# A change to a kernel

A Trainium2 kernel in raw Bass. Each change is traced through the code before it is run; then its result is given, and at the end why.

## The inputs

From the reference program:

~~~python
D_MODEL = 2048
BATCH = 1
SEQ = 256
DEPTH = 1
MIX_WIDTH = D_MODEL
GROUP_WIDTH = MIX_WIDTH // 4
HEAD_DIM = 128
N_HEADS_PER_MIXER = GROUP_WIDTH // HEAD_DIM
CHUNK = 128
SHORT_CONV = 3
CONFORMER_CONV = 31
POOL_WINDOWS = (2, 4, 8, 16)
POOL_GROUP = GROUP_WIDTH // len(POOL_WINDOWS)
D_FF = ((8 * D_MODEL // 3 + 255) // 256) * 256
PLE_DIM = 256
EPS = 1e-6
A_COLS = 2 * GROUP_WIDTH
B_COLS = 3 * GROUP_WIDTH
C_COLS = 2 * GROUP_WIDTH
D_COLS = GROUP_WIDTH
IN_COLS = A_COLS + B_COLS + C_COLS + D_COLS
N_MIXERS = 4
N_SWA = (DEPTH + 3) // N_MIXERS
N_RWKV = (DEPTH + 2) // N_MIXERS
N_MLSTM = (DEPTH + 1) // N_MIXERS
N_FOX = DEPTH // N_MIXERS
SWA_HEAD_DIM = 64
SWA_HEADS = D_MODEL // SWA_HEAD_DIM
SWA_KV_HEADS = SWA_HEADS // 8
SWA_GROUP = SWA_HEADS // SWA_KV_HEADS
SWA_WIDTH = SWA_HEADS * SWA_HEAD_DIM
SWA_KV_WIDTH = SWA_KV_HEADS * SWA_HEAD_DIM
SWA_IN = 2 * SWA_WIDTH + 2 * SWA_KV_WIDTH
SWA_WINDOW = 128
SWA_BLOCK = 128
REL_BUCKETS = 32
RWKV_N_MIX = 6
def setup_inputs(seed=0):
    out = dict(first_inputs(seed))
    for name, value in second_inputs(seed + 1).items():
        if name != "x":
            out[name + "_2"] = value
    return out
def setup_inputs(seed=0):
    import zlib
    import numpy as np
    out = dict(_drawn_inputs(seed))
    spreads = {}
    factors = {'sgu_ln_g': 5.931,
     'sgu_ln_b': 8.0,
     'sgu_b': 4.144,
     'cf_conv_b': 4.358,
     'cf_ln_g': 3.477,
     'cf_ln_b': 8.0,
     'norm_ple_g': 7.846,
     'rel_bias_2': 2.821,
     'swa_norm_2': 4.48,
     'swa_q_gain_2': 8.0,
     'swa_k_gain_2': 8.0,
     'swa_sinks_2': 32.509}
    for name, (base, spread) in spreads.items():
        noise = np.random.default_rng([zlib.crc32(name.encode()), seed]).standard_normal(out[name].shape)
        drawn = base * np.exp(spread * noise) if base else spread * noise
        out[name] = __import__('jax').numpy.asarray(drawn.astype(out[name].dtype))
    for name, factor in factors.items():
        out[name] = (out[name] * factor).astype(out[name].dtype)
    return out
~~~

## The kernel

This version passes the check below. Parts that the changes do not touch are left out, as marked.

~~~python
import numpy as np
from contextlib import ExitStack
import concourse.bass as bass
import concourse.mybir as mybir
F32 = mybir.dt.float32
F32R = mybir.dt.float32r
ALU = mybir.AluOpType
ACT = mybir.ActivationFunctionType
AX = mybir.AxisListType.X
P = 128
D = 2048
S = 256
T = S // P
CW = 512
NG = D // CW
KT = D // P
CK = 2
EPS = 1e-6
RAW = 8
SPL = 4
TAPS = 31
WINDOWS = (2, 4, 8, 16)
HD = 64
HG = 8
MASKED = -1e30
IN_ORDER = (6, 5, 2, 4, 3, 7, 1, 0)
U_G, U_A, U_H, U_CG, U_BG, U_D, U_V, U_U = range(8)
OUT_ROWS = (4, 6, 12, 14, 0, 2, 8, 10)
SWA_ORDER = (4, 0, 1, 2, 3, 5, 6, 7, 8)
UNITS = [(8, e) for e in "adadaaaa"]
UNITS += [(1, "a")] * 4
UNITS += [(8, "d")] * 4
FFN_UNIT = len(UNITS)
# ... lines 34 to 37 left out
PLE_UNIT = len(UNITS)
UNITS += [(8, "a")] * 4
SWA_UNIT = len(UNITS)
UNITS += [(8, "a")] * 9
SO_UNIT = len(UNITS)
UNITS += [(8, "d")] * 4
START = [sum(n for n, _ in UNITS[:u]) for u in range(len(UNITS) + 1)]
PROJ_UNIT, OUT_UNIT = 8, 12
WOVEN = [(0, c) for c in range(6)] + [(1, c) for c in range(6)] + [(0, 6), (0, 7), (1, 6), (1, 7)]
DOWN = WOVEN + [(d, c) for d in (2, 3) for c in range(8)]
TAIL = [(0, c) for c in range(4)] + [(1, c) for c in range(4)] + [(0, 4), (0, 5), (1, 4), (1, 5)]
TAIL += [(d, c) for d in (2, 3) for c in range(6)]
LAST_CHUNK = {u: START[u + 1] for u in range(len(UNITS))}
# ... lines 51 to 55 left out
HALVES = "d" + "xx" * 4 + "d" + "dx" + "aa" + "aa" + "dd" + "aa" + "xx" + "dd" + "aa" + "xx"
H_MIX, H_X, H_VEC, H_INIT, H_HC, H_SC, H_BG, H_PZ, H_PO, H_CB, H_CN, H_OA = 0, 1, 9, 10, 12, 14, 16, 18, 20, 22, 24, 26
H_SWA = len(HALVES)
HALVES += "xx"
H_Q, H_PV = {}, {}
# ... lines 61 to 69 left out
T_FFN, T_HID, T_PLE, T_SWA, T_K, T_OG = 0, 4, 15, 19, 22, 23
def low_count(n):
    return n + 1 - (n >= T_K)
ROUNDS = ((0, 0, 8, 1), (1, 0, 4, 2), (1, 4, 4, 2))
ATT = START[SWA_UNIT]
POOL_LOW = [ATT + 26 + 8 * g + i for g in range(4) for i in (0, 3, 6)]
BUSY = (35, 40, 47, 56, 57, 60, 61, 62, 63)
class Lap:
    def __init__(self, oct=0, a=0, d=0, h=0, turns=0):
        self.oct, self.a, self.d, self.h, self.turns = oct, a, d, h, turns
    @classmethod
    def at(cls, r, j=0):
        return cls(12 * r + 2 * j, 4 * r + j, 8 * r + j, 0, 4 * r + j)
ONCE = Lap()
# ... lines 84 to 96 left out
def pool_counts():
    return np.array([[min(t + 1, w) for w in WINDOWS for t in range(16)]], np.float32)
def build(nc, x, p, norm_mix_g, w_in, sgu_ln_g, sgu_ln_b, sgu_w, sgu_b, sc_conv_w, cf_conv_w,
# ... lines 100 to 102 left out
    def rows(w):
        return w.rearrange("l (k p) n -> p (l k) n", p=P)
# ... lines 105 to 108 left out
    parked = nc.dram_tensor("parked", (P, 1024), F32, kind="Internal").ap()
    parked_p = [nc.dram_tensor(f"parked_p{i}", (P, 1024), F32, kind="Internal").ap() for i in range(4)]
    with ExitStack() as ctx:
        def sb(name, shape, dt=F32):
            return ctx.enter_context(nc.sbuf_tensor(name, shape, dt))
        def bank(name):
            return ctx.enter_context(nc.psum_tensor(name, [P, 512], F32))
        def sem(name):
            return ctx.enter_context(nc.semaphore(name))
# ... lines 118 to 120 left out
        with ExitStack() as first:
            yh, yl = (first.enter_context(nc.sbuf_tensor(n, [P, KT, S], F32R)) for n in ("yh", "yl"))
        with ExitStack() as second:
            third_bias = second.enter_context(nc.sbuf_tensor("third_bias", [P, D], F32))
            prob = [second.enter_context(nc.sbuf_tensor(f"prob{i}", [P, 1024], F32)) for i in range(2)]
            other_bias = second.enter_context(nc.sbuf_tensor("other_bias", [P, D], F32))
            prob += [second.enter_context(nc.sbuf_tensor(f"prob{i}", [P, 1024], F32)) for i in range(2, 4)]
# ... lines 128 to 133 left out
        def tok(i):
            return tile[i][:].rearrange("p (t n) -> p t n", t=T)
        def feat(i):
            return tile[i][:].rearrange("p (k n) -> p k n", k=4)
# ... lines 138 to 162 left out
        V_MIX, V_FFN, V_PLE, V_FIN, V_SWA = 0, 16, 32, 48, 64
        V_CB, V_LG, V_LB, V_SC, V_PS, V_SB, V_Q, V_K = 80, 84, 88, 92, 104, 108, 112, 113
        R_X, R_SGU, R_CONF, R_FFN, R_PLE, R_FIN, R_SWA, R_K, R_Q = range(9)
# ... lines 166 to 210 left out
        blocks_done = sem("blocks_done")
        turned = sem("turned")
        low_by_pool = sem("low_by_pool")
        p_blocks = sem("p_blocks")
        p_out = [sem(f"p_out{i}") for i in range(4)]
        p_in = [sem(f"p_in{i}") for i in range(4)]
        blocks_out = sem("blocks_out")
# ... lines 218 to 220 left out
        def wait_left(eng, u, lap=ONCE):
            e = UNITS[u][1]
            n = sum(1 for _, o in UNITS[:u + 1] if o == e)
            eng.wait_ge(left[e], n + (lap.a if e == "a" else lap.d))
        def wait_unit(eng, u, lap=ONCE):
            eng.wait_ge(used, LAST_CHUNK[u] + 8 * lap.oct)
        def wait_low(eng, s, lap=ONCE):
            if s in POOL_LOW:
                eng.wait_ge(low_by_pool, POOL_LOW.index(s) + 1)
            else:
                eng.wait_ge(lo_ready, s + 1 - sum(1 for i in POOL_LOW if i < s) + 8 * lap.oct)
        def taker(h):
            return "a" if HALVES[h] == "a" else "d"
        def wait_half_left(eng, h, lap=ONCE):
            n = sum(1 for i in range(h + 1) if taker(i) == taker(h))
            eng.wait_ge(tp_left[taker(h)], n + (lap.h if taker(h) == "d" else 0))
        def wait_half(eng, h, lap=ONCE):
            eng.wait_ge(tp_ready, h + 1 + lap.h)
        def hi_count(h):
            return sum(1 for i in range(h + 1) if HALVES[i] == "x")
        def bank_of(h):
            return (sp if h in (H_X + 2, H_X + 3, H_X + 6, H_X + 7) else tp)[h % 2]
        def before(h):
            if h in (H_MIX, H_X, H_X + 2, H_X + 3):
                return None
            return h - 4 if H_X + 4 <= h <= H_X + 9 else h - 2
        def half_tile(h):
            return bank_of(h)[:].rearrange("p (k n) -> p k n", k=2)
# ... lines 249 to 269 left out
        def turn_buffers(n):
            if n < T_PLE:
                return tile[2][:], tile[3][:]
            if n < T_K:
                i = 2 * ((n - T_PLE) % 2)
                return tile[2 + i][:], tile[3 + i][:]
            if n == T_K:
                return wide[:, 0, 1024:], wide[:, 0, 1024:]
            i = (n - T_OG) % 2
            return tile[(5, 3)[i]][:], tile[(5, 3)[i]][:]
        def bias_of(g):
            return (big, other_bias, third_bias)[g % 3][:].rearrange("p (h n) -> p h n", h=HG)
        out_t = wide[:].rearrange("p t n -> p (t n)").rearrange("p (k n) -> p k n", k=KT)
        def turned_tile(n):
            return turn_buffers(n)[1].rearrange("p (q k t n) -> p k t q n", q=4, k=4, t=T)
        def quarters(dst):
            return dst.rearrange("p k (t q n) -> p k t q n", t=T, q=4)
        def conv_operands(lag, f):
            col = 4 * (TAPS - 1 - lag) + f
            return feat(0)[:, f, 0:S - lag], cw[:, col:col + 1], vec[:, V_CB + f:V_CB + f + 1]
        block = ctx.enter_context(nc.Block())
        @block.sync
        def _(sp_):
            def load(s, view, k, col, lap=ONCE):
                if s >= RAW:
                    wait_low(sp_, s - RAW, lap)
                sp_.dma_start(w_raw[:, s % RAW], view[:, bass.ds(k, CK), bass.ds(col, CW)]).then_inc(
                    raw_in[s % RAW], 16)
            def move(n, lap=ONCE, freed=None):
                if freed is not None:
                    sp_.wait_ge(turned, 64 * n)
                    sp_.wait_ge(turned_lo, low_count(freed))
                put(n, lap)
                fetch(n, lap)
            def put(n, lap=ONCE):
                sp_.wait_ge(blocks_done, n + 1 + lap.turns)
                sp_.dma_start(parked[:, :], turn_buffers(n)[0]).then_inc(blocks_out, 16)
            def from_quarters(dst, scratch, landed):
                blocks = scratch.rearrange("(q j) (r m) -> r j q m", q=4, r=4)
                for r in range(4):
                    sp_.dma_start(dst[32 * r:32 * (r + 1)].rearrange("p (q m) -> p q m", q=4), blocks[r]).then_inc(landed, 16)
            def fetch(n, lap=ONCE):
                sp_.wait_ge(blocks_out, 16 * (n + 1) + 16 * lap.turns)
                from_quarters(turn_buffers(n)[1], parked, turned)
            def put_probs(n):
                sp_.wait_ge(p_blocks, n + 1)
                sp_.dma_start(parked_p[n % 4][:, :], prob[n % 4][:]).then_inc(p_out[n % 4], 16)
            def fetch_probs(n):
                sp_.wait_ge(p_out[n % 4], 16 * (n // 4 + 1))
                from_quarters(prob[n % 4], parked_p[n % 4], p_in[n % 4])
            for c in range(8):
                cols = slice(S * c, S * (c + 1))
                sp_.dma_start(resid[:, :, cols], x_v[:, :, cols]).then_inc(x_in[c], 16)
                load(c, win_v, CK * c, CW * IN_ORDER[0])
            for dst, src in small_loads:
                sp_.dma_start(dst, src).then_inc(params_in, 16)
            for u in range(1, 8):
                for c in range(8):
                    load(START[u] + c, win_v, CK * c, CW * IN_ORDER[u])
            for j in range(NG):
                load(START[PROJ_UNIT + j], wpp_v, 0, CW * j)
            for j in range(NG):
                for c in range(8):
                    load(START[OUT_UNIT + j] + c, wout_v, OUT_ROWS[c], CW * j)
                    if j >= 2 and c == 4:
                        move(T_FFN + j - 2)
            def load_pair(s, col, lap=ONCE, n=None):
                for c in range(8):
                    load(s + c, wg_v, CK * c, col, lap)
                for c in range(8):
                    load(s + 8 + c, wu_v, CK * c, col, lap)
                    if n is not None and c == 5:
                        move(n, lap)
            for n, (i, c) in enumerate(WOVEN):
                load(START[FFN_UNIT] + n, (wg_v, wu_v)[i], CK * c, 0)
                if n in (4, 12):
                    move(T_FFN + 2 + n // 8)
            with sp_.Fori(0, 2) as r:
                with sp_.Fori(0, 3) as j:
                    load_pair(START[FFN_UNIT + 2], (r * 4 + j) * CW + CW, Lap.at(r, j), T_HID)
                for n, (d, c) in enumerate(DOWN):
                    load(START[FFN_UNIT + 8] + n, wd_v, r * KT + CK * c, CW * d, Lap.at(r))
                    if n == 12:
                        move(T_HID + 3, Lap.at(r))
                load_pair(START[FFN_UNIT + 12], r * (4 * CW) + 4 * CW, Lap.at(r))
            base = FFN_UNIT + 26
            with sp_.Fori(0, 2) as j:
                load_pair(START[base], j * CW + 9 * CW, Lap(oct=2 * j, turns=j), T_HID + 8)
            for n, (d, c) in enumerate(TAIL):
                load(START[base + 4] + n, wd_v, 2 * KT + CK * c, CW * d)
                if n == 12:
                    move(T_HID + 10)
                if n == 22:
                    move(T_PLE)
            for n, (j, c) in enumerate(DOWN):
                load(START[PLE_UNIT] + n, wpg_v, CK * c, CW * j)
                if n == 0:
                    move(T_PLE + 1, freed=T_PLE - 1)
                if n == 6:
                    move(T_PLE + 2, freed=T_PLE)
                if n == 12:
                    move(T_PLE + 3, freed=T_PLE + 1)
                if n == 26:
                    move(T_SWA, freed=T_PLE + 2)
                if n == 28:
                    move(T_SWA + 1, freed=T_PLE + 3)
            for j, col in enumerate(SWA_ORDER):
                for c in range(8):
                    load(START[SWA_UNIT + j] + c, swi_v, CK * c, CW * col)
                    if (j, c) == (0, 4):
                        move(T_SWA + 2, freed=T_SWA)
                    if (j, c) == (3, 2):
                        put(T_K)
                    if (j, c) == (3, 4):
                        fetch(T_K)
                    if c == 0 and j >= 6:
                        fetch_probs(3 * (j - 6) + 2)
                    if c == 0 and j == 8:
                        fetch(T_OG)
                    if c == 1 and 5 <= j <= 8:
                        fetch_probs(3 * (j - 5))
                    if c == 2 and 5 <= j <= 8:
                        put_probs(3 * (j - 5) + 1)
                    if c == 4 and 5 <= j <= 8:
                        fetch_probs(3 * (j - 5) + 1)
                    if c == 6 and 5 <= j <= 8:
                        put_probs(3 * (j - 5) + 2)
                    if c == 6 and j >= 7:
                        put(T_OG + j - 7)
                    if c == 7 and 4 <= j <= 7:
                        put_probs(3 * (j - 4))
            for n, (d, c) in enumerate(DOWN):
                load(START[SO_UNIT] + n, swo_v, CK * c, CW * d)
                if n == 0:
                    fetch_probs(11)
                    fetch(T_OG + 1)
                if n == 5:
                    put(T_OG + 2)
                if n == 6:
                    fetch(T_OG + 2)
                if n == 12:
                    put(T_OG + 3)
                if n == 13:
                    fetch(T_OG + 3)
            for j in range(NG - 1):
                wait_left(sp_, SO_UNIT + j)
                sp_.dma_start(out_v[:, :, CW * j:CW * (j + 1)], resid[:, :, CW * j:CW * (j + 1)]).then_inc(stored, 16)
            for t in range(T):
                sp_.wait_ge(last_sums, t + 1)
                sp_.dma_start(out_v[:, t, 3 * CW:], resid[:, t, 3 * CW:]).then_inc(stored, 16)
            sp_.wait_ge(stored, 16 * (NG - 1 + T))
        @block.gpsimd
        def _(pool):
            pool.memset(ident[:], 0.0).then_inc(consts, 1)
            pool.memset(minus_half[:], -0.5).then_inc(consts, 1)
            pool.wait_ge(consts, 2)
            pool.affine_select(out=ident[:], in_=ident[:], compare_op=ALU.not_equal, fill=1.0, base=0,
                               pattern=[[-1, P]], channel_multiplier=1).then_inc(consts, 1)
            pool.wait_ge(consts, 3)
            pool.memset(tile[4][32:33, 896:928], 1.0).then_inc(consts, 1)
            pool.wait_ge(consts, 4)
            pool.wait_ge(x_in[3], 16)
            for dst, src in other_loads:
                pool.dma_start(dst, src).then_inc(late_in, 16)
            pool.wait_ge(late_in, 16 * len(other_loads))
            causal = tile[6][:, 0:512].rearrange("p (h n) -> p h n", h=4)
            pool.affine_select(out=causal, in_=causal, compare_op=ALU.is_ge, fill=0.0, base=0,
                               pattern=[[0, 4], [-1, P]], channel_multiplier=1).then_inc(masked, 1)
            def rsqrt(k, src, n, scale):
                pool.wait_ge(want, k + 1)
                pool.tensor_scalar(eps_ms[:, k, 0:n], src, scale, EPS, ALU.mult, ALU.add).then_inc(eps_done, 1)
                pool.wait_ge(eps_done, k + 1)
                pool.tensor_tensor(rs[:, k, 0:n], eps_ms[:, k, 0:n], minus_half[:, 0:n], ALU.pow).then_inc(got, 1)
            rsqrt(R_X, ms[:, R_X, 0:T], T, 1.0 / D)
            pool.wait_ge(bias_sb, 1)
            pool.dma_start(bias_rows, tile[4][0:32, 512:896]).then_inc(bias_out, 16)
            rsqrt(R_SGU, mv[:, :, 1], 8, 1.0)
            rsqrt(R_CONF, cmv[:, :, 1], T, 1.0)
            pool.wait_ge(sgu_ready, 1)
            pool.dma_start(big[:, :], final_norm_g.rearrange("(l n) -> l n", l=1).partition_broadcast(P)).then_inc(bias_in, 16)
            for k in (R_FFN, R_PLE, R_FIN):
                rsqrt(k, ms[:, k, 0:T], T, 1.0 / D)
            rsqrt(R_SWA, ssq_x1[:], T, 1.0 / D)
            def load_bias(g):
                src = bass.AP(bias_rows.tensor, g * HG * 3 * P, [[1, P], [3 * P, HG], [1, 2 * P]])
                pool.dma_start(bias_of(g), src).then_inc(bias_tile[g % 3], 16)
            def weights_low(i):
                s = POOL_LOW[i]
                pool.wait_ge(hi_ready, s + 1)
                pool.tensor_tensor(w_lo[:, s % SPL], w_raw[:, s % RAW], w_hi[:, s % SPL].bitcast(F32),
                                   ALU.subtract).then_inc(low_by_pool, 1)
            pool.wait_ge(x1_ready, 1)
            pool.wait_ge(bias_out, 16)
            load_bias(0)
            wait_left(pool, PLE_UNIT + 3)
            load_bias(1)
            load_bias(2)
            rsqrt(R_K, ms[:, R_K, 0:8], 8, 1.0 / HD)
            for g in range(4):
                wait_left(pool, SWA_UNIT + 1 + g)
                pool.tensor_tensor(tile[5][:], tile[1][:], tile[1][:], ALU.mult).then_inc(q_squares, 1)
                if g:
                    weights_low(3 * g - 2)
                rsqrt(R_Q + g, ms[:, R_Q + g, :], 16, 1.0 / HD)
                if g:
                    weights_low(3 * g - 1)
                if g == 1:
                    pool.wait_ge(scored, 3)
                    load_bias(3)
                weights_low(3 * g)
            for i in (10, 11):
                weights_low(i)
        @block.scalar
        def _(act):
            def split(s, lap=ONCE):
                act.wait_ge(raw_in[s % RAW], 16 * (s // RAW + 1) + 16 * lap.oct)
                if s >= SPL:
                    act.wait_ge(used, s - SPL + 1 + 8 * lap.oct)
                act.activation(w_hi[:, s % SPL], w_raw[:, s % RAW], ACT.Copy).then_inc(hi_ready, 1)
            def take(u, dst, func, scale, lap=ONCE):
                wait_unit(act, u, lap)
                for t in range(T):
                    s_ = scale if isinstance(scale, float) else scale[:, t:t + 1]
                    last = act.activation(dst[:, t], acc[u % 2][t][:], func, scale=s_)
                last.then_inc(left["a"], 1)
            def high(h, dst, gains=None, lap=ONCE, halves=2):
                for i in range(halves):
                    wait_half(act, h + i, lap)
                    if gains is None:
                        last = act.activation(dst[:, 2 * i:2 * i + 2], half_tile(h + i), ACT.Copy)
                    else:
                        for k in range(2):
                            last = act.activation(dst[:, 2 * i + k], half_tile(h + i)[:, k], ACT.Copy,
                                                  scale=gains[:, 2 * i + k:2 * i + k + 1])
                    last.then_inc(feat_hi, 1)
            def turned_high(n, dst, gains=None, lap=ONCE):
                act.wait_ge(turned, 64 * (n + 1) + 64 * lap.turns)
                src, dst = turned_tile(n), quarters(dst)
                if gains is None:
                    for t in range(T):
                        last = act.activation(dst[:, :, t], src[:, :, t], ACT.Copy)
                else:
                    for k in range(4):
                        last = act.activation(dst[:, k], src[:, k], ACT.Copy, scale=gains[:, k:k + 1])
                last.then_inc(turned_hi, 1)
            def ffn_turned_high(j):
                turned_high(T_FFN + j, yh[:, 4 * j:4 * j + 4], vec[:, V_FFN + 4 * j:V_FFN + 4 * j + 4])
            def ple_turned_high(j):
                turned_high(T_PLE + j, yh[:, 4 * j:4 * j + 4], vec[:, V_PLE + 4 * j:V_PLE + 4 * j + 4])
            def swa_turned_high(j):
                turned_high(T_SWA + j, hh[:, 4 * j:4 * j + 4], gfs[:, 4 * j:4 * j + 4])
            def keys():
                act.wait_ge(turned, 64 * (T_K + 1))
                for t in range(T):
                    last = act.activation(quarters(feat(3))[:, :, t], turned_tile(T_K)[:, :, t], ACT.Copy)
                last.then_inc(turned_hi, 1)
            def copy(h, dst, scale=1.0):
                for i in range(2):
                    wait_half(act, h + i)
                    act.activation(dst[:, 512 * i:512 * (i + 1)], tp[(h + i) % 2][:], ACT.Copy,
                                   scale=scale).then_inc(tp_left["a"], 1)
            def square(row, j, junk=6):
                if row or j:
                    act.wait_ge(squares, 8 * row + 2 * j)
                for t in range(T):
                    act.activation(tok(junk)[:, t], resid[:, t, CW * j:CW * (j + 1)], ACT.Square,
                                   accum_out=ssq[:, row, t, j:j + 1]).then_inc(squares, 1)
# ... lines 537 to 646 left out
                    if c == 11:
                        wait_left(act, base - 1, lap)
                        take(base, tok(0), ACT.Silu, rf, lap)
            for n in range(len(TAIL)):
                split(START[base + 4] + n)
                if n == 9:
                    turned_high(T_HID + 10, hh[:, 8:12])
                if n in (14, 16, 22):
                    d = (14, 16, 22).index(n)
                    wait_left(act, base + 4 + d)
                    square(2, d)
                if n in (19, 22):
                    ple_turned_high((19, 22).index(n))
            rp = rs[:, R_PLE]
            for n in range(len(DOWN)):
                split(START[PLE_UNIT] + n)
                if n == 3:
                    ple_turned_high(2)
                if n == 4:
                    wait_left(act, PLE_UNIT - 1)
                    square(2, 3)
                if n == 9:
                    ple_turned_high(3)
                if n in (17, 19, 27):
                    j = (17, 19, 27).index(n)
                    if j == 0:
                        act.wait_ge(got, R_PLE + 1)
                    else:
                        act.wait_ge(x1_ready, j)
                    take(PLE_UNIT + j, tok(0), ACT.Sigmoid, rp)
                if n in (18, 20, 28):
                    j = (18, 20, 28).index(n)
                    act.wait_ge(x1_ready, j + 1)
                    square(3, j)
                if n in (23, 27):
                    swa_turned_high((23, 27).index(n))
            def exp(g, r):
                n = 3 * g + r
                _, h0, nh, nk = ROUNDS[r]
                act.wait_ge(smax, n + 1)
                sv = tile[(2, 6)[n % 2]][:].rearrange("p (h n) -> p h n", h=nh)
                for i in range(nh):
                    act.activation(sv[:, i], sv[:, i], ACT.Exp, bias=negm[:, n, i:i + 1],
                                   accum_out=ssum[:, n, i:i + 1])
                act.activation(ssink[:, n, 0:nh], ssink[:, n, 0:nh], ACT.Exp).then_inc(expd, 1)
            def keep_output(g, r):
                t, h0, nh, _ = ROUNDS[r]
                h = H_PV[g, r]
                wait_half(act, h)
                dst = out_t[:, 4 * g + h0 // 2:4 * g + (h0 + nh) // 2, P * t:P * (t + 1)]
                src = tp[h % 2][:, 0:HD * nh].rearrange("p (q k n) -> p k q n", q=4, n=32)
                act.activation(dst.rearrange("p k (q n) -> p k q n", q=4), src, ACT.Copy).then_inc(tp_left["a"], 1)
            def og_high(g):
                act.wait_ge(og_ready, g + 1)
                q = slice(4 * g, 4 * g + 4)
                act.activation(oh[:, q], out_t[:, q], ACT.Copy).then_inc(turned_hi, 1)
            for v in range(9):
                for c in range(8):
                    split(START[SWA_UNIT + v] + c)
                    if (v, c) == (0, 2):
                        swa_turned_high(2)
                    if (v, c) == (0, 3):
                        act.wait_ge(x1_ready, 3)
                        take(PLE_UNIT + 3, tok(0), ACT.Sigmoid, rp)
                    if (v, c) == (0, 4):
                        act.wait_ge(x1_ready, 4)
                        square(3, 3)
                    if (v, c) == (0, 5):
                        high(H_SWA, hh[:, 12:16], gfs[:, 12:16])
                    if (v, c) in ((0, 7), (1, 0)):
                        t = v
                        act.wait_ge(x1_ready, 5)
                        act.activation(wide[:, t], resid[:, t], ACT.Square,
                                       accum_out=ssq_x1[:, t:t + 1]).then_inc(squares, 1)
                    if (v, c) == (1, 3):
                        act.wait_ge(prod, 2)
                        take(SWA_UNIT, tok(0), ACT.Copy, rr)
                    if (v, c) == (2, 6):
                        keys()
                    if c == 1 and 3 <= v <= 6:
                        copy(H_Q[v - 3], tile[4], gqk[:, 0:1])
                    if c == 2 and 4 <= v <= 7:
                        exp(v - 4, 2)
                    if c == 3 and 2 <= v <= 5:
                        if v > 2:
                            act.wait_ge(q_squares, v - 2)
                        take(SWA_UNIT + v - 1, tok(1), ACT.Copy, rr)
                    if c == 3 and v >= 6:
                        if v > 6:
                            act.wait_ge(blocks_done, T_OG + v - 6)
                        take(SWA_UNIT + v - 1, tok(1), ACT.Silu, rr)
                    if c == 3 and 5 <= v <= 8:
                        keep_output(v - 5, 1)
                    if c == 4 and 3 <= v <= 6:
                        exp(v - 3, 0)
                    if c == 4 and v >= 7:
                        og_high(v - 7)
                    if c == 6 and 5 <= v <= 8:
                        keep_output(v - 5, 2)
                    if c == 6 and 4 <= v <= 7:
                        keep_output(v - 4, 0)
                    if c == 7 and 3 <= v <= 6:
                        exp(v - 3, 1)
            for n in range(len(DOWN)):
                split(START[SO_UNIT] + n)
                if n == 3:
                    act.wait_ge(blocks_done, T_OG + 3)
                    take(SO_UNIT - 1, tok(1), ACT.Silu, rr)
                if n == 4:
                    og_high(2)
                if n == 10:
                    og_high(3)
        @block.vector
        def _(dve):
            steps = [0]
            def step(ins):
                steps[0] += 1
                ins.then_inc(vstep, 1)
                dve.wait_ge(vstep, steps[0])
            def split(s, lap=ONCE):
                if s in POOL_LOW:
                    return
                dve.wait_ge(hi_ready, s + 1 + 8 * lap.oct)
                dve.tensor_tensor(w_lo[:, s % SPL], w_raw[:, s % RAW], w_hi[:, s % SPL].bitcast(F32),
                                  ALU.subtract).then_inc(lo_ready, 1)
            def low(h, dst, hi, gains=None, lap=ONCE, halves=2):
                for i in range(halves):
                    dve.wait_ge(feat_hi, hi_count(h + i) + lap.h)
                    if gains is None:
                        last = dve.tensor_tensor(dst[:, 2 * i:2 * i + 2], half_tile(h + i),
                                                 hi[:, 2 * i:2 * i + 2].bitcast(F32), ALU.subtract)
                    else:
                        for k in range(2):
                            f = 2 * i + k
                            last = dve.scalar_tensor_tensor(dst[:, f], half_tile(h + i)[:, k], gains[:, f:f + 1],
                                                            hi[:, f].bitcast(F32), ALU.mult, ALU.subtract)
                    last.then_inc(tp_left["d"], 1)
            def turn(n, src):
                into = turn_buffers(n)[0].rearrange("p (r k t n) -> p k r t n", r=4, k=4, t=T)
                for t in range(T):
                    block = src[:, t].rearrange("p (k r n) -> p k r n", k=4, r=4)
                    last = dve.transpose(into[:, :, :, t], block)
                last.then_inc(blocks_done, 1)
            def turned_low(n, dst, hi, gains=None, lap=ONCE):
                dve.wait_ge(turned_hi, n + 1 + lap.turns)
                src, dst, hi = turned_tile(n), quarters(dst), quarters(hi.bitcast(F32))
                if gains is None:
                    for t in range(T):
                        last = dve.tensor_tensor(dst[:, :, t], src[:, :, t], hi[:, :, t], ALU.subtract)
                else:
                    for k in range(4):
                        for t in range(T):
                            last = dve.scalar_tensor_tensor(dst[:, k, t], src[:, k, t], gains[:, k:k + 1], hi[:, k, t],
                                                            ALU.mult, ALU.subtract)
                last.then_inc(turned_lo, 1)
            def ffn_turned_low(j):
                q = slice(4 * j, 4 * j + 4)
                turned_low(T_FFN + j, yl[:, q], yh[:, q], vec[:, V_FFN + 4 * j:V_FFN + 4 * j + 4])
            def ple_turned_low(j):
                q = slice(4 * j, 4 * j + 4)
                turned_low(T_PLE + j, yl[:, q], yh[:, q], vec[:, V_PLE + 4 * j:V_PLE + 4 * j + 4])
            def swa_turned_low(j):
                q = slice(4 * j, 4 * j + 4)
                turned_low(T_SWA + j, hl[:, q], hh[:, q], gfs[:, q])
            def add_resid(u, j, lap=ONCE):
                wait_unit(dve, u, lap)
                for t in range(T):
                    cols = resid[:, t, CW * j:CW * (j + 1)]
                    last = dve.tensor_tensor(cols, acc[u % 2][t][:], cols, ALU.add)
                last.then_inc(left["d"], 1)
            def request(k, count):
                dve.wait_ge(squares, count)
                dve.tensor_reduce(ms[:, k, 0:T], ssq[:, {R_X: 0, R_FFN: 1, R_PLE: 2, R_FIN: 3}[k]], AX,
                                  ALU.add).then_inc(want, 1)
            rx = rs[:, R_X]
            wait_half(dve, H_MIX)
            dve.tensor_copy(vec[:, V_MIX:V_MIX + KT], tp[H_MIX % 2][:, 0:KT]).then_inc(tp_left["d"], 1)
            def conv_steps(lag):
                for f in range(4):
                    dst, (src, w_, bias) = feat(1)[:, f, lag:S], conv_operands(lag, f)
                    if lag == 0:
                        dve.tensor_scalar(dst, src, w_, bias, ALU.mult, ALU.add).then_inc(conv, 1)
                    else:
                        dve.wait_ge(conv, 4 * (lag - 1) + f + 1)
                        dve.scalar_tensor_tensor(dst, src, w_, dst, ALU.mult, ALU.add).then_inc(conv, 1)
            for u in range(8):
                for c in range(8):
                    s = START[u] + c
                    x_half = slice(2 * c, 2 * c + 2)
                    x_gain = vec[:, V_MIX + 2 * c:V_MIX + 2 * c + 2]
                    if s == 0:
# ... lines 838 to 980 left out
            def hidden(u, lap=ONCE):
                wait_left(dve, u, lap)
                wait_unit(dve, u + 1, lap)
                for t in range(T):
                    last = dve.scalar_tensor_tensor(tok(1)[:, t], acc[(u + 1) % 2][t][:], rf[:, t:t + 1],
                                                    tok(0)[:, t], ALU.mult, ALU.mult)
                last.then_inc(left["d"], 1)
# ... lines 988 to 1047 left out
            def add_gated(j):
                wait_left(dve, PLE_UNIT + j)
                step(dve.tensor_tensor(tok(0), tok(0), wide[:, :, CW * j:CW * (j + 1)], ALU.mult))
                cols = resid[:, :, CW * j:CW * (j + 1)]
                dve.tensor_tensor(cols, cols, tok(0), ALU.add).then_inc(x1_ready, 1)
# ... lines 1053 to 1072 left out
            def query_stats(g):
                dve.wait_ge(q_squares, g + 1)
                dve.tensor_reduce(ms[:, R_Q + g, :], tile[5][:].rearrange("p (h n) -> p h n", n=HD), AX,
                                  ALU.add).then_inc(want, 1)
            def turn_probs(g, r):
                n = 3 * g + r
                dve.wait_ge(expd, n + 1)
                if n >= 4:
                    wait_half(dve, H_PV[divmod(n - 4, 3)])
                dve.transpose(prob[n % 4][:].rearrange("p (r b n) -> p b r n", r=4, n=32),
                              tile[(2, 6)[n % 2]][:].rearrange("p (b r n) -> p b r n", r=4, n=32)).then_inc(p_blocks, 1)
            def softmax_max(g, r):
                n = 3 * g + r
                t, h0, nh, nk = ROUNDS[r]
                dve.wait_ge(scores, n + 1)
                if r == 0:
                    dve.wait_ge(got, R_Q + g + 1)
                    dve.wait_ge(bias_tile[g % 3], 16 * (g // 3 + 1))
                if n >= 2:
                    dve.wait_ge(p_blocks, n - 1)
                w = P * nk
                sv = tile[(2, 6)[n % 2]][:].rearrange("p (h n) -> p h n", h=nh)
                bias = bias_of(g)
                for i in range(nh):
                    src = sp[i % 2][:, w * (i // 2):w * (i // 2) + w]
                    h = h0 + i
                    last = dve.scalar_tensor_tensor(sv[:, i], src, rs[:, R_Q + g, 8 * t + h:8 * t + h + 1],
                                                    bias[:, h, 0:w][:, ::-1], ALU.mult, ALU.add)
                last.then_inc(scored, 1)
                dve.wait_ge(scored, n + 1)
                step(dve.tensor_reduce(smx[:, n, 0:nh], sv, AX, ALU.max))
                of_group = slice(HG * g + h0, HG * g + h0 + nh)
                step(dve.scalar_tensor_tensor(negm[:, n, 0:nh], smx[:, n, 0:nh], -1.0, neg_sinks[:, of_group],
                                              ALU.mult, ALU.min))
                dve.tensor_tensor(ssink[:, n, 0:nh], sinks[:, of_group], negm[:, n, 0:nh], ALU.add).then_inc(smax, 1)
            def denominators(g, r):
                n = 3 * g + r
                _, h0, nh, _ = ROUNDS[r]
                den = rden[:, 3 * g + (r > 0), h0:h0 + nh]
                dve.wait_ge(expd, n + 1)
                step(dve.tensor_tensor(den, ssum[:, n, 0:nh], ssink[:, n, 0:nh], ALU.add))
                step(dve.reciprocal(den, den))
            def scale_gate(g):
                wait_left(dve, SWA_UNIT + 5 + g)
                by = rden[:, 3 * g:3 * g + 2].unsqueeze(3).to_broadcast([P, T, HG, HD])
                gate_ = tile[1][:].rearrange("p (t h n) -> p t h n", t=T, h=HG)
                dve.tensor_tensor(gate_, gate_, by, ALU.mult).then_inc(gate_scaled, 1)
            def turn_gate(g):
                dve.wait_ge(gate_scaled, g + 1)
                turn(T_OG + g, tok(1))
            def gated(g):
                wait_half_left(dve, H_PV[g, 2])
                dve.wait_ge(turned, 64 * (T_OG + g + 1))
                gate_ = turned_tile(T_OG + g)
                cols = out_t[:, 4 * g:4 * g + 4].rearrange("p k (t q n) -> p k t q n", t=T, q=4)
                for t in range(T):
                    last = dve.tensor_tensor(cols[:, :, t], cols[:, :, t], gate_[:, :, t], ALU.mult)
                last.then_inc(og_ready, 1)
            def og_low(g):
                dve.wait_ge(turned_hi, T_OG + g + 1)
                q = slice(4 * g, 4 * g + 4)
                dve.tensor_tensor(ol[:, q], out_t[:, q], oh[:, q].bitcast(F32), ALU.subtract).then_inc(turned_lo, 1)
            for v in range(9):
                for c in range(8):
                    split(START[SWA_UNIT + v] + c)
                    if (v, c) == (0, 2):
                        swa_turned_low(2)
                    if (v, c) == (0, 3):
                        add_gated(3)
                    if (v, c) == (0, 5):
                        low(H_SWA, hl[:, 12:16], hh[:, 12:16], gfs[:, 12:16])
                        request(R_FIN, 32)
                    if (v, c) == (0, 6):
                        dve.wait_ge(got, R_FIN + 1)
                        dve.wait_ge(bias_in, 16)
                        for t in range(T):
                            last = dve.scalar_tensor_tensor(resid[:, t], resid[:, t], rs[:, R_FIN, t:t + 1], big[:],
                                                            ALU.mult, ALU.mult)
                        last.then_inc(x1_ready, 1)
                    if (v, c) == (1, 1):
                        dve.wait_ge(squares, 34)
                        dve.engine_nop().then_inc(want, 1)
                    if (v, c) == (1, 2):
                        dve.wait_ge(got, R_SWA + 1)
                        dve.tensor_tensor(rr[:], rs[:, R_FIN, 0:T], rs[:, R_SWA, 0:T], ALU.mult).then_inc(prod, 1)
                    if (v, c) == (2, 0):
                        wait_left(dve, SWA_UNIT)
                        kv = tok(0)[:, :, 0:256]
                        step(dve.tensor_tensor(tok(5)[:, :, 0:256], kv, kv, ALU.mult))
                        for t in range(T):
                            last = dve.tensor_reduce(ms[:, R_K, 4 * t:4 * t + 4],
                                                     tok(5)[:, t, 0:256].rearrange("p (h n) -> p h n", n=HD), AX, ALU.add)
                        last.then_inc(want, 1)
                    if (v, c) == (2, 1):
                        dve.wait_ge(got, R_K + 1)
                        for t in range(T):
                            k_ = tok(0)[:, t, 0:256].rearrange("p (h n) -> p h n", n=HD)
                            by = rs[:, R_K, 4 * t:4 * t + 4].unsqueeze(2).to_broadcast([P, 4, HD])
                            kd = tok(2)[:, t].rearrange("p (h d n) -> p h d n", h=4, d=2)
                            for d in range(2):
                                last = dve.tensor_tensor(kd[:, :, d], k_, by, ALU.mult)
                        step(last)
                    if (v, c) == (2, 2):
                        turn(T_K, tok(2))
                    if c == 0 and 4 <= v <= 7:
                        softmax_max(v - 4, 2)
                    if c == 1 and 4 <= v <= 7:
                        turn_probs(v - 4, 1)
                        denominators(v - 4, 1)
                    if c == 2 and 3 <= v <= 6:
                        softmax_max(v - 3, 0)
                    if c == 3 and v >= 6:
                        scale_gate(v - 6)
                    if c == 3 and v >= 7:
                        gated(v - 7)
                    if c == 4 and 4 <= v <= 7:
                        turn_probs(v - 4, 2)
                        denominators(v - 4, 2)
                    if c == 4 and v >= 7:
                        og_low(v - 7)
                    if c == 5 and 3 <= v <= 6:
                        softmax_max(v - 3, 1)
                    if c == 5 and v >= 6:
                        turn_gate(v - 6)
                    if c == 6 and 3 <= v <= 6:
                        turn_probs(v - 3, 0)
                        denominators(v - 3, 0)
                    if c == 7 and 2 <= v <= 5:
                        query_stats(v - 2)
            for n in range(len(DOWN)):
                split(START[SO_UNIT] + n)
                if n == 3:
                    scale_gate(3)
                    gated(2)
                if n == 4:
                    turn_gate(3)
                    og_low(2)
                if n == 9:
                    gated(3)
                if n == 10:
                    og_low(3)
                if n in (17, 19, 27):
                    d = (17, 19, 27).index(n)
                    add_resid(SO_UNIT + d, d)
            for t in range(T):
                dve.wait_ge(last_bank, t + 1)
                cols = resid[:, t, 3 * CW:]
                dve.tensor_tensor(cols, acc[(SO_UNIT + 3) % 2][t][:], cols, ALU.add).then_inc(last_sums, 1)
        @block.tensor
        def _(pe):
            def chunk(s, u, c, xh, xl, lap=ONCE, by_bank=None):
                if c == 0 and u >= 2:
                    wait_left(pe, u - 2, lap)
                wait_low(pe, s, lap)
                n = UNITS[u][0]
                for t in range(T):
                    for k in range(CK):
                        f = CK * c + k
                        dst, tk = acc[u % 2][t][:], slice(P * t, P * (t + 1))
                        pe.matmul(dst, xh[:, f, tk], w_lo[:, s % SPL, k], start=(f == 0), stop=False)
                        pe.matmul(dst, xh[:, f, tk], w_hi[:, s % SPL, k], start=False, stop=False)
                        last = pe.matmul(dst, xl[:, f, tk], w_hi[:, s % SPL, k], start=False,
                                         stop=(f == CK * n - 1))
                    if by_bank is not None:
                        last.then_inc(by_bank, 1)
                if by_bank is None:
                    last.then_inc(used, 1)
            def free(h, lap=ONCE):
                if before(h) is not None:
                    wait_half_left(pe, before(h), lap)
            def to_features(h, src, lap=ONCE):
                for i in range(2):
                    free(h + i, lap)
                    for k in range(2):
                        for t in range(T):
                            f = 2 * i + k
                            last = pe.transpose(half_tile(h + i)[:, k, P * t:P * (t + 1)],
                                                src[:, t, P * f:P * (f + 1)], ident[:])
                    last.then_inc(tp_ready, 1)
            def blocks(h, src, n=8):
                for b in range(n):
                    i = b // 4
                    if b % 4 == 0:
                        free(h + i)
                    last = pe.transpose(tp[(h + i) % 2][:, P * (b % 4):P * (b % 4 + 1)], src(b), ident[:])
                    if b % 4 == 3:
                        last.then_inc(tp_ready, 1)
            def keep_busy(n):
                for _ in range(n):
                    pe.matmul(acc[1][0][:, 0:P], ident[:], ident[:], start=True, stop=True)
            pe.wait_ge(consts, 3)
            keep_busy(5)
            pe.wait_ge(mix_in, 16)
            pe.transpose(tp[H_MIX % 2][:, 0:KT], tile[0][0:KT, 0:P], ident[0:KT, 0:KT]).then_inc(tp_ready, 1)
            def turn_x(c):
                pe.wait_ge(x_in[c], 16)
                free(H_X + c)
                for k in range(2):
                    for t in range(T):
                        f = CK * c + k
                        last = pe.transpose(half_tile(H_X + c)[:, k, P * t:P * (t + 1)],
                                            resid[:, t, P * f:P * (f + 1)], ident[:])
                last.then_inc(tp_ready, 1)
            def first_chunk(c):
                def products(xs, ws, start, stop):
                    for t in range(T):
                        for k in range(CK):
                            f = CK * c + k
                            last = pe.matmul(acc[0][t][:], xs[:, f, P * t:P * (t + 1)], ws[:, c % SPL, k],
                                             start=start and f == 0, stop=stop and f == KT - 1)
                    return last
                pe.wait_ge(feat_hi, hi_count(H_X + c))
                pe.wait_ge(hi_ready, c + 1)
                products(yh, w_hi, True, False)
# ... lines 1287 to 1369 left out
            def pair(s, u, lap, first=False):
                for c in range(16):
                    i, k = WOVEN[c] if first else divmod(c, 8)
                    if first and c in (0, 2, 4, 12):
                        pe.wait_ge(turned_lo, T_FFN + k // 2 + 1)
                    chunk(s + c, u + i, k, yh, yl, lap)
# ... lines 1376 to 1456 left out
            for n, (d, c) in enumerate(DOWN):
                if d == 0 and c in (0, 2, 4, 6):
                    pe.wait_ge(turned_lo, low_count(T_OG + c // 2))
                chunk(START[SO_UNIT] + n, SO_UNIT + d, c, oh, ol, by_bank=last_bank if n == len(DOWN) - 1 else None)
_INS = ["x", "p", "norm_mix_g", "w_in", "sgu_ln_g", "sgu_ln_b", "sgu_w", "sgu_b", "sc_conv_w", "cf_conv_w",
# ... lines 1462 to 1464 left out
def kernel(**inputs):
# ... lines 1466 to 1471 left out
    for name in _INS:
        a = _np.ascontiguousarray(inputs[name])
        arrays[f"in_{name}"] = a
        args.append(nc.dram_tensor(f"in_{name}", a.shape, _mybir.dt.from_np(a.dtype), kind="ExternalInput").ap())
    for name, a in (("buckets", bucket_rows()), ("counts", pool_counts())):
        arrays[f"const_{name}"] = a
        args.append(nc.dram_tensor(f"const_{name}", a.shape, _mybir.dt.float32, kind="ExternalInput").ap())
    out = nc.dram_tensor("out", (1, S, D), _mybir.dt.float32, kind="ExternalOutput").ap()
    bias_rows = nc.dram_tensor("bias_rows", (32, 3 * P), _mybir.dt.float32, kind="Internal").ap()
# ... lines 1481 to 1484 left out
~~~

## The check

Each version is built for the chip and then run in the instruction-level simulator with its race detector on. The run must end, and the outputs must be finite and agree with the reference within bounds. A version can fail by a data race, a semaphore race, a deadlock, NaN or inf, wrong values, a read of memory that it has not written, or a refusal by the build. The simulator fills memory that was never written with NaN and refuses most reads of bytes that still belong to an earlier tile.

## Change 1, to the kernel above

~~~diff
--- before.py
+++ after.py
@@ -384,18 +384,20 @@
                         fetch(T_K)
                     if c == 0 and j >= 6:
                         fetch_probs(3 * (j - 6) + 2)
-                    if c == 0 and j == 8:
-                        fetch(T_OG)
                     if c == 1 and 5 <= j <= 8:
                         fetch_probs(3 * (j - 5))
+                    if (j, c) == (8, 1):
+                        put(T_OG)
+                    if (j, c) == (8, 3):
+                        fetch(T_OG)
                     if c == 2 and 5 <= j <= 8:
                         put_probs(3 * (j - 5) + 1)
                     if c == 4 and 5 <= j <= 8:
                         fetch_probs(3 * (j - 5) + 1)
                     if c == 6 and 5 <= j <= 8:
                         put_probs(3 * (j - 5) + 2)
-                    if c == 6 and j >= 7:
-                        put(T_OG + j - 7)
+                    if (j, c) == (8, 6):
+                        put(T_OG + 1)
                     if c == 7 and 4 <= j <= 7:
                         put_probs(3 * (j - 4))
             for n, (d, c) in enumerate(DOWN):
@@ -739,7 +741,7 @@
                         keep_output(v - 5, 1)
                     if c == 4 and 3 <= v <= 6:
                         exp(v - 3, 0)
-                    if c == 4 and v >= 7:
+                    if (v, c) in ((7, 7), (8, 4)):
                         og_high(v - 7)
                     if c == 6 and 5 <= v <= 8:
                         keep_output(v - 5, 2)
@@ -1183,12 +1185,12 @@
                         softmax_max(v - 3, 0)
                     if c == 3 and v >= 6:
                         scale_gate(v - 6)
-                    if c == 3 and v >= 7:
+                    if (v, c) in ((7, 6), (8, 3)):
                         gated(v - 7)
                     if c == 4 and 4 <= v <= 7:
                         turn_probs(v - 4, 2)
                         denominators(v - 4, 2)
-                    if c == 4 and v >= 7:
+                    if (v, c) in ((7, 7), (8, 4)):
                         og_low(v - 7)
                     if c == 5 and 3 <= v <= 6:
                         softmax_max(v - 3, 1)
~~~

### Trace

**1. The diff, hunk by hunk.**
- Sync queue, SWA loop: `fetch(T_OG)` moves from (8,0) to (8,3), and `put(T_OG)` from (7,6) to (8,1). `put(T_OG + 1)` stays at (8,6). These touch DRAM `parked`, `tile[5]`, `tile[3]`, `blocks_done`, `blocks_out` and `turned`.
- Scalar: `og_high(0)` moves from (7,4) to (7,7); `og_high(1)` stays at (8,4). It touches `out_t`, `oh`, `og_ready` and `turned_hi`.
- Vector: `gated(0)` moves from (7,3) to (7,6), and `og_low(0)` from (7,4) to (7,7). The calls for g = 1 stay at (8,3) and (8,4). These touch `out_t`, `tile[5]`, `turned`, `og_ready`, `ol` and `turned_lo`.
- No allocation, shape or semaphore is new.

**2. Does the sync queue still reach the new put and fetch without a cycle?** `load` does `wait_low(sp_, s - RAW, lap)` with RAW = 8, so the load at (8,c) waits for the low part of chunk (7,c).
- At (8,0), `fetch_probs(8)` needs `put_probs(8)`, issued at (7,6) after `turn_probs(2,2)` on vector (6,4).
- At (8,1), `fetch_probs(9)` needs `put_probs(9)` from (7,7), whose block comes from vector (6,6). Then `put(T_OG)` waits `blocks_done` ≥ 24, which is `turn_gate(0)` at vector (6,5).
- At (8,2), `put_probs(10)` waits `p_blocks` 11, which is `turn_probs(3,1)` at vector (7,1).
- At (8,3) the load needs low (7,3), then `fetch(T_OG)` waits `blocks_out` ≥ 16*24 = 384.

All of these come before vector (7,6), where `gated(0)` now waits for `turned` ≥ 64*24 = 1536. Had `gated(0)` stayed at (7,3), the fetch would still follow only low (7,3), which that iteration produces first. No cycle is found on these queues.

**3. Does the moved chain on scalar and vector close?** `gated(0)` increments `og_ready` at vector (7,6). Scalar (7,7) runs `split` first, then `og_high(0)` waits `og_ready` ≥ 1. Vector (7,7) runs its own split, which needs that scalar split's `hi_ready`, then `og_low(0)` waits `turned_hi` ≥ T_OG+1 = 24. Each wait points backwards. The next scalar chunk only comes later. The order of `turned_hi` and `turned_lo` increments by g is unchanged, so PE's `low_count(T_OG + c // 2)` keeps its meaning.

**4. Is `tile[5]` safe?** `turn_buffers(T_OG)` gives `tile[5]` for both block and turned data. `turn_gate(0)` writes it at (6,5), the put reads it, and the fetch writes it only after `blocks_out` shows the put complete. `gated(0)` reads it after `turned`. The next writer is `turn_gate(2)` at vector (8,5). `gated(0)`'s last `tensor_tensor` increments `og_ready`; scalar (7,7) waits on that and then increments `turned_hi`, and `og_low(0)` at vector (7,7) waits for `turned_hi`. The write at (8,5) therefore follows the completed read. `tile[3]` for T_OG+1 is written at (7,5), as before. These accesses close.

**5. Is DRAM `parked` safe between `fetch(T_OG)` and `put(T_OG + 1)`?** There is one `parked` tensor for all turns. The four DMAs of `from_quarters(turn_buffers(n)[1], parked, turned)` read it, and `sp_.dma_start(parked[:, :], turn_buffers(n)[0])` overwrites it. The put must wait until all four reads of the fetch before it are complete. Inside `put` the only wait is `blocks_done` ≥ n + 1, which says that the vector transpose is done and, with `gated(0)` now behind `turn_gate(1)`, nothing about `turned` ≥ 1536. The order must therefore come from elsewhere.

In the version before the change, `gated(0)` stood at vector (7,3) and waited `turned` ≥ 1536. The vector split of (7,6) came after it in vector order. `load(8,6)` waits for low (7,6), and `put(T_OG + 1)` follows that load. So the fetch was complete before the put was issued.

After the change, iteration (7,6) on vector begins with `split(START[SWA_UNIT + v] + c)`, which increments `lo_ready`, and only then runs `gated(0)`. So `load(8,6)`'s wait is met before any instruction has waited for `turned` 1536.

**6. Does some other wait before that put restore the order?** The sync queue between the fetch at (8,3) and the put at (8,6) does this:
- `load(8,4)`, `load(8,5)` and `load(8,6)` wait for low (7,4), (7,5) and (7,6), all ahead of `gated(0)`.
- `fetch_probs(10)` waits `p_out[2]`, the completion of `put_probs(10)`, issued before the fetch.
- `put_probs(11)` waits `p_blocks` 12: `turn_probs(3,2)` at vector (7,4).
- `put(T_OG + 1)` waits `blocks_done` ≥ 25: `turn_gate(1)` at vector (7,5).

Scalar feeds split (7,6) through `hi_ready`. Its first dependence on the fetch is now `og_high(0)` at (7,7), which is later. `keep_output` and `take` wait on PE halves, units and `blocks_done`. Part of PE's code (`weigh`) is left out; the printed names give its probability data their own `p_in` semaphores. Every printed wait leaves the two unordered.

**7. Does issue order on one queue order them?** Both are issued from sync, the fetch first. The Trainium skill's DMA page states that completion is not FIFO per issuing engine, that descriptors are spread over engines which nothing orders against each other, and that the ordering a kernel author has is the completion semaphore. A fetch spans four DMAs of 32 partitions each while the put spans 128 partitions, so the engine shares differ too. Elsewhere the code guards this very hazard: `move(..., freed=...)` does `sp_.wait_ge(turned, 64 * n)` before its put. That guard is missing here.

**8. Remaining turns.** `fetch(T_OG + 1)` at SO n = 0 is awaited by `gated(1)` at vector (8,3). `put(T_OG + 2)` at n = 5 follows a load that waits for low (8,5), after `gated(1)`, so it is ordered. `put(T_OG + 3)` at n = 12 waits for low of SO n = 4, after `gated(2)` at n = 3, so it is ordered too. `put(T_OG)` overwrites `parked` after `fetch(T_K)`, which `keys()` at scalar (2,6) waited for long before. Only the pair of step 5 is open.

**9. Weighing.** One fault stands: the write of `parked` by `put(T_OG + 1)` is unordered with the reads of `fetch(T_OG)`, because `gated(0)` moved behind the split that releases `load(8,6)`. Timing may leave the values right, but the missing order exists on every schedule, and a race detector should report it. No deadlock was found. The forecast is a data race on DRAM `parked`.

Verdict before the run: it fails with a data race (chance of passing: 8 in 100).

### Result

The version failed with a data race.

~~~text
RaceCondition: Single-core race (core 0)
WRITE(parked) without proper synchronization with prior op READ(parked) that updates turned to 1488, but this WRITE only waited on turned >= 1472. Both are SDMA packets (numbered per (queue, engine) ring, over the whole run, in the order their producers registered them): prior is packets on HWDGE queue of SP (qSPDynamicHW) engines 0,1,2,3,4,5,6,7,8,9,10,11,12,13,14,15 (#654 on engine 0); current is packets on HWDGE queue of SP (qSPDynamicHW) engines 0,1,2,3,4,5,6,7,8,9,10,11,12,13,14,15 (#666 on engine 0): the two DMAs spray these bytes over their engines differently (or the simulator does not [cut]
Prior Instruction I-1373 :  SP DMACopy wait:S[blocks_out]>=384 out=[dt.float32@tile5_set:[[1024, 32], [256, 4], [1, 256]]] in=[dt.float32@parked_set:[[1024, 32], [32768, 4], [1, 256]]] queue=qSPDynamicHW mode=Copy oob_is_err=True cce_op=AluOpType.bypass single_packet=False ant_dge_precooked=True  update:S[turned]+=16
Current Instruction I-1391 :  SP DMACopy wait:S[blocks_done]>=25 out=[dt.float32@parked_set:[[1024, 128], [1, 1024]]] in=[dt.float32@tile3_set:[[1024, 128], [1, 1024]]] queue=qSPDynamicHW mode=Copy oob_is_err=True cce_op=AluOpType.bypass single_packet=False ant_dge_precooked=True  update:S[blocks_out]+=16
~~~

## Trying a fix

Step 5 found this: I-1373, first DMA of `fetch(T_OG)`, raises `turned` to 1488, while I-1391, `put(T_OG + 1)` with `blocks_done` ≥ 25, is ordered only after 1472. The engine detail is cut. A completion wait for 1536 must precede that put; the later puts are ordered.

~~~diff
--- before.py
+++ after.py
@@ -398,4 +398,5 @@
                         put_probs(3 * (j - 5) + 2)
                     if (j, c) == (8, 6):
+                        sp_.wait_ge(turned, 64 * (T_OG + 1))
                         put(T_OG + 1)
                     if c == 7 and 4 <= j <= 7:
~~~

64 * 24 = 1536 is reached only when all four reads of `parked` by `fetch(T_OG)` have completed, so the put follows them. That fetch is already issued at (8,3), after `put(T_OG)`, and `put_probs(11)` stands before the new wait, so no cycle appears. The next increments of `turned` come from SO n = 0, after this wait. A fault in left-out PE code, hidden until now, is the main remaining risk and looks small. Chance of passing: 93 in 100.

The patched version passed the check.

The run confirms that the wait closes the race and that nothing hidden behind it fails the check; the patched version was not run on a chip. The patch cures the fault and keeps every move of the change. It gives up the freedom of the sync queue to issue the put, and the loads behind it, while the fetch is in flight. Calling `gated(0)` at vector (7,5), ahead of the split of (7,6), is another place to mend, not run.

## Why change 1 failed

The DMA page of the Trainium skill decides the case: nothing orders DMAs across the 16 engines, and the completion semaphore is the ordering available. Before the change that wait was borrowed: `gated(0)` made it ahead of the vector split that releases `load(8,6)`. A chip is exposed as well: an unread part of the gate could be replaced by the next group's. How often is not run.

The trace in hindsight. The forecast of a data race on `parked` was right. Steps 5, 6 and 7 decided it and hold: step 5 found the lost wait, step 6 went through the other waits before the put, and step 7 rejected same-queue issue order. Step 6 admits that part of PE's code is unseen (it names `weigh`, which no printed line shows); the message settles that doubt, since it gives the put no later wait on `turned` than 1472. The patched version adds only the wait, and its pass fits step 8's finding that the later puts are ordered and the cycle checks of steps 2 and 3.

To carry over. When a consumer that waits on a DMA's semaphore is moved later on its queue, list every later DMA that relied on that wait through the consumer's queue, above all a rewrite of the scratch the first DMA reads. Issue order on the same DMA queue replaces the lost wait only where both DMAs put the shared bytes on the same ring: within one ring a later packet's write comes after an earlier packet's read, but nothing is ordered across engines.
